# A change to a kernel

A Trainium2 kernel in raw Bass. Each change is traced through the code before it is run; then its result is given, and at the end why.

## The inputs

From the reference program:

~~~python
D_MODEL = 1024
BATCH = 1
SEQ = 1024
DEPTH = 1
N_ATT_HEADS = 4
QK_DIM = 64
V_DIM = 2 * QK_DIM
ATT_QK_WIDTH = N_ATT_HEADS * 2 * QK_DIM
ATT_WIDTH = N_ATT_HEADS * V_DIM
POOL_WINDOWS = (2, 4, 8, 16)
N_POOL_GROUPS = len(POOL_WINDOWS)
POOL_WIDTH = D_MODEL - ATT_WIDTH
POOL_GROUP_DIM = POOL_WIDTH // N_POOL_GROUPS
MIX_WIDTH = ATT_WIDTH + POOL_WIDTH
IN_WIDTH = 2 * ATT_QK_WIDTH + ATT_WIDTH + POOL_WIDTH
N_BUCKETS = 32
MAX_DISTANCE = 128
Q_BLOCK = 128
N_EXPERTS = 32
TOP_K = 4
D_FF = D_MODEL
SWIGLU_LIMIT = 7.0
SWIGLU_ALPHA = 1.702
EXPERT_BLOCK = 128
EPS = 1e-5
kernel_name = "hybrid_diffattn_pool_moe_encoder"
_drawn_inputs = setup_inputs
def setup_inputs(seed: int = 0) -> dict:
    key = jax.random.key(seed)
    ks = jax.random.split(key, 24)
    nrm = lambda k, shape, s: jax.random.normal(k, shape, jnp.float32) * s
    L, D, E, F = DEPTH, D_MODEL, N_EXPERTS, D_FF
    return {
        "x": nrm(ks[0], (BATCH, SEQ, D), 1.0),
        "rel_table": nrm(ks[1], (N_BUCKETS, N_ATT_HEADS), 0.5),
        "norm1": 1.0 + nrm(ks[2], (L, D), 0.05),
        "w_in": nrm(ks[3], (L, D, IN_WIDTH), D ** -0.5),
        "lambda_q1": nrm(ks[4], (L, QK_DIM), 0.1),
        "lambda_k1": nrm(ks[5], (L, QK_DIM), 0.1),
        "lambda_q2": nrm(ks[6], (L, QK_DIM), 0.1),
        "lambda_k2": nrm(ks[7], (L, QK_DIM), 0.1),
        "subln_g": 1.0 + nrm(ks[8], (L, V_DIM), 0.05),
        "w_pool": nrm(ks[9], (L, N_POOL_GROUPS, POOL_GROUP_DIM, POOL_GROUP_DIM), POOL_GROUP_DIM ** -0.5),
        "pool_scale": 1.0 + nrm(ks[10], (L, POOL_WIDTH), 0.1),
        "w_out": nrm(ks[11], (L, MIX_WIDTH, D), MIX_WIDTH ** -0.5),
        "norm2": 1.0 + nrm(ks[12], (L, D), 0.05),
        "w_router": nrm(ks[13], (L, D, E), D ** -0.5),
        "b_router": nrm(ks[14], (L, E), 0.01),
        "w_gate": nrm(ks[15], (L, E, D, F), D ** -0.5),
        "b_gate": nrm(ks[16], (L, E, F), 0.01),
        "w_up": nrm(ks[17], (L, E, D, F), D ** -0.5),
        "b_up": nrm(ks[18], (L, E, F), 0.01),
        "w_down": nrm(ks[19], (L, E, F, D), F ** -0.5),
        "b_down": nrm(ks[20], (L, E, D), 0.01),
        "final_norm": 1.0 + nrm(ks[21], (D,), 0.05),
    }
def setup_inputs(seed=0):
    import zlib
    import numpy as np
    out = dict(_drawn_inputs(seed))
    spreads = {}
    factors = {'b_router': 2.685, 'b_gate': 8.0, 'b_up': 22.55, 'b_down': 8.0}
    for name, (base, spread) in spreads.items():
        noise = np.random.default_rng([zlib.crc32(name.encode()), seed]).standard_normal(out[name].shape)
        drawn = base * np.exp(spread * noise) if base else spread * noise
        out[name] = __import__('jax').numpy.asarray(drawn.astype(out[name].dtype))
    for name, factor in factors.items():
        out[name] = (out[name] * factor).astype(out[name].dtype)
    return out
~~~

## The kernel

This version passes the check below. Parts that the changes do not touch are left out, as marked.

~~~python
import math
from contextlib import ExitStack
import concourse.bass as bass
from concourse import mybir
F32 = mybir.dt.float32
BF16 = mybir.dt.bfloat16
I32 = mybir.dt.int32
U32 = mybir.dt.uint32
ALU = mybir.AluOpType
ACT = mybir.ActivationFunctionType
AX_X = mybir.AxisListType.X
P = 128
SEQ = 1024
D = 1024
TT = SEQ // P
DT = D // P
HALF = 512
HEADS = 4
QK = 64
# ... lines 20 to 23 left out
BIAS_W = 1920
EXPERTS = 32
TOP_K = 4
CHUNK = 128
MAX_ITEMS = SEQ * TOP_K // CHUNK + EXPERTS
BLK = 256
UNIT = 4
KINDS = 3
TABLE = MAX_ITEMS + 3
ROW_SET = 8
ROW_SETS = EXPERTS // ROW_SET
# ... lines 35 to 41 left out
def encoder_kernel(nc, t, out):
    with ExitStack() as ctx:
        def sb(name, cols, dt=F32):
            return ctx.enter_context(nc.sbuf_tensor(name, [P, cols], dt))
        def sem(name):
            return ctx.enter_context(nc.semaphore(name))
# ... lines 48 to 50 left out
        X = sb("x", 8192)
        Z = sb("work", 19552)
        PS = ctx.enter_context(nc.psum_tensor("psum", [P, 8 * HALF], F32))
# ... lines 54 to 59 stand in the diff
        neglam = sb("neglam", 1)
        halfneg = sb("halfneg", UNIT)
# ... lines 62 to 97 left out
        prob = Z[:, 12352:12352 + SETS * 2048].rearrange("p (s m n) -> p s m n", s=SETS, m=2)
        aT = Z[:, 18528:19552].rearrange("p (k n) -> p k n", k=TT)
# ... lines 100 to 106 stand in the diff
        pick = Z[:, 6400:7424].rearrange("p (i k e) -> p i k e", i=TT, k=TOP_K)
        after = Z[:, 8448:8512].bitcast(BF16)
        ones = Z[:, 8512:8576].bitcast(BF16)
        onesf = Z[:, 8576:8704]
        diag = Z[:, 8704:8704 + 4 * TABLE]
# ... lines 112 to 117 left out
        parts_e = parts.rearrange("p (e i c) -> p e i c", e=EXPERTS, i=TT)
        parts_i = parts.rearrange("p (e i c) -> p i e c", e=EXPERTS, i=TT)
        taken = [9000]
        def small(cols):
            taken[0] += cols
            assert taken[0] <= 12288
            return Z[:, taken[0] - cols:taken[0]]
# ... lines 125 to 128 left out
        mask = small(128).bitcast(BF16).rearrange("p (i e) -> p i e", i=TT)
        over = small(7 * EXPERTS).rearrange("p (e c) -> p e c", e=EXPERTS)
        gate = small(32).rearrange("p (i k) -> p i k", i=TT)
        b_r, cnt, nit, endi, shift, onese, is_exp, ejunk, iota_e = (small(EXPERTS) for _ in range(9))
        gsum, ginv, iota_p, iota_t, missing, limits = (small(c) for c in (8, 8, 1, 1, 1, 7))
# ... lines 134 to 155 stand in the diff
        last_of, first = bounds[:, 0:TABLE], bounds[:, 2 * TABLE:]
        total = small(2)[0:1, :].bitcast(I32)
# ... lines 158 to 186 left out
        brep_d = nc.dram_tensor("bias_rows_repeated", [HEADS, P, 2048], F32)
# ... lines 188 to 244 left out
        s_lgt = sem("router_logits_ready")
        s_small2 = sem("router_in")
# ... lines 247 to 253 stand in the diff
        s_mask = sem("mask_ready")
        s_rank = sem("rank_psum")
        s_gex = sem("gate_shift_ready")
        s_ge = sem("gate_exp_ready")
# ... lines 258 to 267 stand in the diff
        s_accin = sem("residual_stored")
        s_found = sem("places_ready")
        s_dest = sem("dest_ready")
        s_gates = sem("gates_ready")
        s_parts = sem("parts_ready")
# ... lines 273 to 276 left out
        s_xtp = sem("rows_psum")
        s_xT = sem("xT_ready")
# ... lines 279 to 308 left out
        s_ldve = sem("last_item_step")
# ... lines 310 to 313 left out
        s_dve = sem("dve_step")
# ... lines 315 to 321 left out
        def proj_out(n):
            half, c = divmod(n, 16)
            cols = slice(half * HALF, (half + 1) * HALF)
# ... lines 325 to 335 left out
        def _(sp):
# ... lines 337 to 344 left out
            for dst, src in ((reltab, t["rel_table"]), (onehot, t["onehot"]),
                             (edge[:, :], t["edges"].partition_broadcast(P))):
                sp.dma_start(dst, src).then_inc(s_small, 16)
# ... lines 348 to 355 left out
            for h in range(HEADS):
                sp.wait_ge(s_proj, N_PROJ // 2 + 4 if h < 2 else N_PROJ)
                src = bass.AP(brep_d, h * P * 2048 + P - 1, [[2047, P], [1, BIAS_W]])
# ... lines 359 to 366 stand in the diff
            for n, name in enumerate(("b_gate", "b_up", "b_down")):
                sp.dma_start(brows[:, n * D:(n + 1) * D], t[name][0]).then_inc(s_brow, 16)
            wgu_d = [t[name][0].rearrange("e (k p) n -> p e k n", p=P) for name in ("w_gate", "w_up")]
            wdn_d = t["w_down"][0].rearrange("e (k p) n -> p e k n", p=P)
            def load_gu(m, half, e):
                ks = slice(4 * half, 4 * half + 4)
                src = wgu_d[m][:, e, ks, :]
                if len(src.shape) == 4:
                    src = src.rearrange("p e k n -> p (e k) n")
                sp.dma_start(wgu[:, m, ks, :], src).then_inc(s_wk[half], 16)
            def load_dn(half, e):
                ks = slice(4 * half, 4 * half + 4)
                src = wdn_d[:, e, ks, :]
                if len(src.shape) == 4:
                    src = src.rearrange("p e k n -> p (e k) n")
                sp.dma_start(wdn[:, ks, :], src).then_inc(s_wk[2 + half], 16)
            def bias_rows(b):
                for part in range(3):
                    to = slice(32 * b + part, 32 * b + part + 3 * ROW_SET - 2, 3)
                    dst = brow_sets[to, :].rearrange("p (s n) -> p s n", s=ROW_SETS)
                    for m in range(2):
                        sp.dma_start(dst[:, :, m * BLK:(m + 1) * BLK], bsrc[part, b, :, :, m, :]).then_inc(s_browin, 16)
                    sp.dma_start(dst[:, :, HALF:], dsrc[part, b % 2]).then_inc(s_browin, 16)
# ... lines 390 to 414 left out
            n_items = sp.value_load(total[0:1, 0:1], min_val=EXPERTS, max_val=MAX_ITEMS)
# ... lines 416 to 431 left out
            kind = sp.value_load(items[0:1, bass.ds(n_items + (2 * TABLE - 1), 1)], min_val=0, max_val=KINDS - 1)
# ... lines 433 to 442 left out
        def _(pl):
            step = [0]
            def link(ins):
                step[0] += 1
                ins.then_inc(s_pl, 1)
                pl.wait_ge(s_pl, step[0])
# ... lines 449 to 464 left out
            for g in range(GROUPS):
                src = pT[:, g, :]
                lo, hi = 1, SEQ + 2 * PAD
                for r in range(g + 1):
                    dst = win[:, r % 2, :]
# ... lines 470 to 474 left out
                    src = dst
# ... lines 476 to 516 left out
            def gate_parts(i):
# ... lines 518 to 526 left out
                pl.tensor_copy(parts_i[:, i, :, 5], rest).then_inc(s_parts, 1)
                pl.wait_ge(s_parts, i + 1)
# ... lines 529 to 546 left out
            n_items = pl.value_load(total[0:1, 0:1], min_val=EXPERTS, max_val=MAX_ITEMS)
            with pl.Fori(0, MAX_ITEMS) as j:
                with pl.If(j < n_items - 1):
                    gather_rows(j + 2)
                    pl.wait_ge(s_yr, UNIT * j + 2 * UNIT)
                    pl.sem_inc(s_begin, 1)
                    for b in range(UNIT):
                        pl.indirect_dma_start(acc_d[:, :], bass.IndirectOffsetOnAxis(dest[:, b:b + 1], 0),
                                              yrow[:, b * BLK:(b + 1) * BLK], None,
                                              compute_op=ALU.add).then_inc(s_yst[b], 16)
                    for b in range(UNIT):
                        pl.wait_ge(s_yst[b], 16 * j + 16)
                    pl.sem_inc(s_added, 1)
            pl.wait_ge(s_xg, n_items * 16 + 16)
# ... lines 561 to 567 stand in the diff
                                      bass.IndirectOffsetOnAxis(dest[:, b:b + 1], 0)).then_inc(s_ylast, 16)
            for lo, hi in ((0, 2), (2, 4), (4, 8)):
                pl.wait_ge(s_fss, hi)
                link(pl.tensor_scalar(fms[:, lo:hi], fsum[:, lo:hi], 1.0 / D, EPS, ALU.mult, ALU.add))
# ... lines 572 to 583 left out
        def _(act):
            for dst, src in ((grows[0:8, :], t["norm1"][0].rearrange("(a n) -> a n", n=P)),
# ... lines 586 to 588 left out
                act.dma_start(dst, src).then_inc(s_grows, 16)
# ... lines 590 to 594 left out
            for n in range(0, N_PROJ, 2):
# ... lines 596 to 607 left out
                dst, scale = proj_out(n)
# ... lines 609 to 693 left out
            def move_xT(n, q):
                act.wait_ge(s_xtp, 2 * n + (q + 1))
                act.activation(xT[:, 4 * q:4 * q + 4, :].rearrange("p k c -> p (k c)"), bank(7),
                               ACT.Copy).then_inc(s_xT, 1)
            def choose(e, of_set):
                act.activation(brow, brow_sets[:, of_set], ACT.Copy, scale=of_place[:, e]).then_inc(s_chosen, 1)
# ... lines 700 to 704 left out
            n_items = act.value_load(total[0:1, 0:1], min_val=EXPERTS, max_val=MAX_ITEMS)
            act.sem_inc(s_yr, UNIT)
            act.sem_inc(s_added, 1)
            act.sem_inc(s_aTm, 1)
            def sigmoid(j, b):
                act.wait_ge(s_gu, UNIT * j + b + 1)
                act.activation(sig[:, b, :], bank(b, BLK), ACT.Sigmoid, scale=ALPHA).then_inc(s_sig, 1)
# ... lines 712 to 720 left out
            with act.Fori(0, MAX_ITEMS) as j:
                with act.If(j < n_items - 1):
# ... lines 723 to 731 left out
                    move_xT(j + 1, 1)
# ... lines 733 to 739 stand in the diff
                                       scale=dgate[:, b:b + 1]).then_inc(s_yr, 1)
            last = act.value_load(total[0:1, 1:2], min_val=EXPERTS - 1, max_val=MAX_ITEMS - 1)
            move_xT(n_items, 0)
# ... lines 743 to 747 left out
            act.wait_ge(s_k03, n_items)
# ... lines 749 to 764 left out
        def _(dve):
            step = [0]
            def link(ins):
                step[0] += 1
                ins.then_inc(s_dve, 1)
                dve.wait_ge(s_dve, step[0])
# ... lines 771 to 773 left out
            dve.tensor_scalar(subg[:, :], gains[:, 20:21], 1.0 - LAM_INIT, None, ALU.mult).then_inc(s_gains, 1)
# ... lines 775 to 801 left out
            def proj_moves(half):
                for n in range(half * 16 + 1, half * 16 + 16, 2):
                    dve.wait_ge(s_proj, n + 1)
                    dst, scale = proj_out(n)
# ... lines 806 to 823 left out
            def logits(u, m):
# ... lines 825 to 835 left out
                at = (TT - 1 - i) * P
# ... lines 837 to 859 left out
            def residual(i):
                for q in range(2):
                    n = 2 * i + q
                    dve.wait_ge(s_y1, n + 1)
                    part = xv[:, i, q * HALF:(q + 1) * HALF]
# ... lines 865 to 867 left out
            def norm_rows(i):
# ... lines 869 to 874 left out
                dve.scalar_tensor_tensor(xn[:, i % 2, :], xv[:, i, :], rstd[:, i:i + 1], gain2, ALU.mult,
                                         ALU.mult).then_inc(s_xn, 1)
            def top_k(i):
                dve.wait_ge(s_rsum, i + 1)
                dve.tensor_tensor(logit[:, i, :], bank(6 + i % 2, EXPERTS, P), b_r, ALU.add).then_inc(s_lgt, 1)
# ... lines 880 to 885 left out
                with nc.allow_low_precision(reason="sums of one 1 at most"):
                    dve.tensor_reduce(mask[:, i, :], pick[:, i, :, :].rearrange("p k e -> p e k"), AX_X,
                                      ALU.add).then_inc(s_mask, 1)
                dve.tensor_scalar(gate[:, i, :], top[:, i, 0:TOP_K], top[:, i, 0:1], None,
                                  ALU.subtract).then_inc(s_gex, 1)
            def finish_gates(i):
                dve.wait_ge(s_ge, i + 1)
                link(dve.reciprocal(ginv[:, i:i + 1], gsum[:, i:i + 1]))
                dve.tensor_scalar(gate[:, i, :], gate[:, i, :], ginv[:, i:i + 1], None, ALU.mult).then_inc(s_gates, 1)
            def split_bias(n):
                src, cols = brows[:, n * D:(n + 1) * D], slice(n * D, (n + 1) * D)
# ... lines 897 to 900 left out
                dve.tensor_copy(biasp[0:EXPERTS, cols], src).then_inc(s_split, 1)
                dve.wait_ge(s_split, 5 * n + 1)
                dve.tensor_tensor(brest, src, biasp[0:EXPERTS, cols], ALU.subtract).then_inc(s_split, 1)
                dve.wait_ge(s_split, 5 * n + 2)
                dve.tensor_copy(bmid, brest).then_inc(s_split, 1)
                dve.tensor_copy(biasp[EXPERTS:2 * EXPERTS, cols], brest).then_inc(s_split, 1)
# ... lines 907 to 909 left out
                last = dve.tensor_copy(biasp[2 * EXPERTS:3 * EXPERTS, cols], brest)
                if n == 2:
# ... lines 912 to 919 stand in the diff
                if i < TT:
# ... lines 921 to 930 left out
            dve.scalar_tensor_tensor(slot[:, :, :], bank(5, TT * EXPERTS).rearrange("p (i e) -> p i e", i=TT), 1.0,
                                     mask[:, :, :], ALU.add, ALU.mult).then_inc(s_slot, 1)
# ... lines 933 to 935 left out
            def item_slots(chain, e, n):
                own = slot[:, :, e].rearrange("p i e -> p (i e)")
                chain(dve.scalar_tensor_tensor(col, own, last_of[:, n], own, ALU.is_le, ALU.mult))
                chain(dve.tensor_scalar(col, col, first[:, n], None, ALU.subtract))
# ... lines 940 to 975 stand in the diff
            link(dve.tensor_scalar(nit, nit, 1.0, None, ALU.add))
            link(dve.tensor_tensor_scan(endi, onese, nit, 0.0, ALU.mult, ALU.add))
            link(dve.scalar_tensor_tensor(shift, endi, -float(CHUNK), cnt, ALU.mult, ALU.add))
            link(dve.tensor_scalar(is_exp, endi, iota_p, None, ALU.is_le))
            link(dve.tensor_reduce(of_p[:, 0:1], is_exp, AX_X, ALU.add))
# ... lines 981 to 986 left out
            link(dve.scalar_tensor_tensor(of_p[:, 2:3], of_p[:, 1:2], 97.0, less, ALU.is_lt, ALU.add))
            link(dve.tensor_scalar(of_p[:, 3:4], of_p[:, 1:2], 1.0 - CHUNK, 1.0, ALU.add, ALU.max))
            for n in range(4):
                dve.tensor_scalar(diag[:, n * TABLE:(n + 1) * TABLE], ident[:, 0:TABLE], of_p[:, n:n + 1], None,
                                  ALU.mult).then_inc(s_diag, 1)
# ... lines 992 to 1024 stand in the diff
                dve.tensor_scalar(ucl[:, b, :], bank(b, BLK, BLK), LIMIT + 1.0, 1.0 - LIMIT, ALU.min,
                                  ALU.max).then_inc(s_ucl, 1)
                dve.tensor_tensor(gact[:, b, :], bank(b, BLK), sig[:, b, :], ALU.mult).then_inc(s_sg, 1)
                dve.wait_ge(s_ucl, UNIT * j + b + 1)
                dve.wait_ge(s_sg, UNIT * j + b + 1)
                dve.scalar_tensor_tensor(hid[:, b, :], gact[:, b, :], ACT_LIMIT, ucl[:, b, :], ALU.min,
                                         ALU.mult).then_inc(s_hid, 1)
            with dve.Fori(0, MAX_ITEMS) as j:
                with dve.If(j < n_items - 1):
                    local = [0]
                    def chain(ins):
                        local[0] += 1
# ... lines 1037 to 1068 stand in the diff
            for i in range(TT):
                dve.wait_ge(s_frs, i + 1)
                dve.scalar_tensor_tensor(xv[:, i, :], xv[:, i, :], frs[:, i:i + 1], gfin, ALU.mult,
                                         ALU.mult).then_inc(s_fo, 1)
            dve.wait_ge(s_dps, n_items)
            dve.wait_ge(s_ylast, 16 * UNIT)
            for b in range(UNIT):
                dve.scalar_tensor_tensor(yrow[:, b * BLK:(b + 1) * BLK], bank(4 + b // 2, BLK, (b % 2) * BLK),
                                         dgate[:, b:b + 1], ylast[:, b * BLK:(b + 1) * BLK], ALU.mult,
                                         ALU.add).then_inc(s_fy, 1)
            dve.wait_ge(s_glast, 32)
# ... lines 1080 to 1086 stand in the diff
                dve.scalar_tensor_tensor(yrow[:, b * BLK:(b + 1) * BLK], yrow[:, b * BLK:(b + 1) * BLK], lrs[:, b:b + 1],
                                         glast[:, b * BLK:(b + 1) * BLK], ALU.mult, ALU.mult).then_inc(s_lo, 1)
        @block.tensor
        def _(pe):
# ... lines 1091 to 1156 left out
            def scores(u):
# ... lines 1158 to 1160 left out
                for c in range(2):
                    for m in range(2):
                        rows = slice(m * QK, (m + 1) * QK)
# ... lines 1164 to 1225 left out
            def router(i):
# ... lines 1227 to 1229 left out
                for r in range(2):
                    for c in range(4):
                        at = (6 + i % 2) * HALF
# ... lines 1233 to 1235 left out
            def router_sum(i):
                pe.wait_ge(s_rpart, i + 1)
# ... lines 1238 to 1244 stand in the diff
                    if i == 2:
                        xn_transposes(0)
# ... lines 1247 to 1264 left out
            pe.wait_ge(s_x1, 2 * TT)
            rank(TT - 1).then_inc(s_rank, 1)
# ... lines 1267 to 1304 stand in the diff
            second = pe.value_load(items[0:1, 1:2], min_val=0, max_val=EXPERTS - 1)
# ... lines 1306 to 1319 stand in the diff
            third_expert = pe.alloc_register("third_expert")
            pe.reg_load(next_tokens, items[0:1, TABLE:TABLE + 1])
            pe.reg_load(loaded_expert, items[0:1, 0:1])
# ... lines 1323 to 1326 left out
            def item(j, e, e2, tokens):
                def bias(b):
# ... lines 1329 to 1335 left out
                    cols = P if tokens == 128 else 64 if b < 2 else 32
# ... lines 1337 to 1340 left out
                def gate_up_32(b, ks):
                    for k in ks:
                        for c in range(4):
                            out = PS[32 * c:32 * c + 32, b * HALF:(b + 1) * HALF].rearrange("p (m n) -> p m n", m=2)[:, :, 0:P]
                            at = b * HALF + c * P
                            mm = pe.matmul(out, xT[:, k, 0:32], wgu[:, :, k, at:at + P], start=False, stop=(k == DT - 1))
                    return mm
                def gate_up(b, ks):
                    if tokens == 32:
                        return gate_up_32(b, ks)
                    lo, cols, groups = (0, P, 1) if tokens == 128 else (0, 64, 2) if b < 2 and tokens > 32 else \
# ... lines 1352 to 1365 left out
                def down_bias():
# ... lines 1367 to 1376 left out
                    if tokens in (32, 96):
                        at = 4 * HALF + (2 * BLK if tokens == 96 else 0)
# ... lines 1379 to 1405 left out
                def down_rest():
                    pe.wait_ge(s_aTm, UNIT * j + 2 + 2)
                    at = 4 * HALF + 2 * BLK
# ... lines 1409 to 1418 left out
                def down_32(b, blocks=range(4)):
                    pe.wait_ge(s_aTm, UNIT * j + b + 2)
                    pe.wait_ge(s_wk[2 + b], 16 * e + 16)
                    for c in blocks:
                        for h in range(4):
                            mm = pe.matmul(PS[32 * h:32 * h + 32, 4 * HALF:4 * HALF + BLK],
                                           actT[:, 2 * b, 32 * c:32 * c + 32],
# ... lines 1426 to 1435 stand in the diff
                pe.wait_ge(s_hid, UNIT * j + UNIT)
                if tokens == 32:
                    pe.sem_inc(s_pbegin, 1)
# ... lines 1439 to 1442 left out
                mm.then_inc(s_k03, 1)
                def rows(q):
                    if q == 0:
                        pe.wait_ge(s_xg, 16 * j + 32)
# ... lines 1447 to 1454 stand in the diff
                def hidden(b):
                    transposes(b).then_inc(s_htp, 1 if b < units - 1 else UNIT - b)
                def next_item():
                    pe.reg_load(next_tokens, items[0:1, bass.ds(j + (TABLE + 1), 1)])
                    pe.reg_load(loaded_expert, items[0:1, bass.ds(j + 1, 1)])
                    pe.reg_alu(next_expert, loaded_expert, 0, ALU.max)
                    pe.reg_load(third_expert, items[0:1, bass.ds(j + 3, 1)])
                if tokens == 32:
# ... lines 1463 to 1468 stand in the diff
                    down_32(0, range(0, 2))
# ... lines 1470 to 1472 left out
                if tokens == 64:
# ... lines 1474 to 1479 stand in the diff
                    down_64(0, 0)
# ... lines 1481 to 1483 left out
                    down_64(1, 1).then_inc(s_dps, 1)
# ... lines 1485 to 1490 stand in the diff
                    hidden(1)
                    rows(1)
# ... lines 1493 to 1498 left out
                    down_rest().then_inc(s_dps, 1)
# ... lines 1500 to 1505 stand in the diff
                    gate_up_ends(3)
                    next_item()
                    hidden(2)
                    rows(1)
# ... lines 1510 to 1520 left out
            def run_item(tokens):
                with here(f"experts_{tokens}"):
                    j = pe.snap(turn, min_val=0, max_val=MAX_ITEMS - 1)
                    e = pe.snap(next_expert, min_val=0, max_val=EXPERTS - 1)
                    e2 = pe.snap(third_expert, min_val=0, max_val=EXPERTS - 1)
# ... lines 1526 to 1547 left out
def kernel(**inputs):
# ... lines 1549 to 1558 left out
    at = np.concatenate([np.arange(8), np.arange(SEQ - 8, SEQ)])
    edges = []
    for w in (2, 4, 8, 16):
        lo, hi = np.maximum(at - w // 2, 0), np.minimum(at - w // 2 + w - 1, SEQ - 1)
        edges.append(1.0 / (hi - lo + 1))
    edges = np.concatenate(edges)[None, :].astype(np.float32)
    p, b = np.arange(P)[:, None], np.arange(UNIT)[None, :]
# ... lines 1566 to 1577 stand in the diff
    share[:, :, 0, UNIT] = EPS
# ... lines 1579 to 1594 left out
~~~

## The check

Each version is built for the chip and then run in the instruction-level simulator with its race detector on. The run must end, and the outputs must be finite and agree with the reference within bounds. A version can fail by a data race, a semaphore race, a deadlock, NaN or inf, wrong values, a read of memory that it has not written, or a refusal by the build. The simulator fills memory that was never written with NaN and refuses most reads of bytes that still belong to an earlier tile.

## Change 1, to the kernel above

~~~diff
--- before.py
+++ after.py
@@ -54,6 +54,11 @@
         xv = X[:, :].rearrange("p (t d) -> p t d", t=TT)
         def bank(b, n=HALF, at=0):
             return PS[:, b * HALF + at:b * HALF + at + n]
+        def index_out(b):
+            return bank(b, CHUNK, BLK)
+        rows_out, next_out = bank(6, 3, 400), bank(6, 1, 404)
+        second_rows_out = bank(5, 3, 400)
+        places_out = bank(6, 2 * UNIT, 408).rearrange("p (b c) -> p b c", c=2)
         ident = sb("ident", P)
         gains = sb("gains", 24)
         subg = sb("subg", 1)
@@ -100,7 +105,6 @@
         xn = Z[:, 0:2048].rearrange("p (b n) -> p b n", b=2)
         h2T = Z[:, 2048:4096].rearrange("p (b k n) -> p b k n", b=2, k=DT)
         w_r = Z[:, 4096:4352].rearrange("p (k e) -> p k e", k=DT)
-        spreadf = Z[:, 4352:5120]
         gain2 = Z[:, 5120:6144]
         junk2 = Z[:, 7424:8448]
         rparts = Z[:, 6144:6400].rearrange("p (b c) -> p b c", b=2)
@@ -134,22 +138,22 @@
         of_p, ofc, less = (small(c) for c in (4, 1, 1))
         iota_c = small(CHUNK)
         pickT = small(512).bitcast(BF16).rearrange("p (i c) -> p i c", i=TT)
-        gpick = Z[:, taken[0] - 512:taken[0] - 512 + TOP_K * EXPERTS].rearrange("p (k e) -> p k e", k=TOP_K)
+        gpick = small(TOP_K * EXPERTS).rearrange("p (k e) -> p k e", k=TOP_K)
         pick0 = small(512).bitcast(BF16).rearrange("p (i c) -> p i c", i=TT)
-        spread = small(384).bitcast(BF16).rearrange("p (r c) -> p r c", r=6)
+        sel = small(8).bitcast(BF16)
+        parts_own = small(24).bitcast(BF16).rearrange("p (i c) -> p i c", i=TT)
         onesb = small(64).bitcast(BF16)
         col = small(8)
         idx = small(1).bitcast(U32)
-        new, empty, keep0 = small(1), small(1), small(1)
-        idxb = small(4).bitcast(BF16)
-        found = small(8).rearrange("p (a b) -> p a b", a=2)
-        lost = small(4)
-        later, nextitem = small(8), small(8)
+        new, empty = small(1), small(1)
+        parts_now, parts_next = (small(CHUNK // 2).bitcast(BF16) for _ in range(2))
+        found, lost, later = small(4), small(4), small(8)
         dest = small(4).bitcast(U32)
         dgate = small(4)
-        tables = small(24 + 2 * EXPERTS)
+        tables = small(40 + 2 * EXPERTS)
         place, away, of_row = tables[:, 0:12], tables[:, 12:24], tables[:, 24:24 + EXPERTS]
         of_place = tables[:, 24 + EXPERTS:24 + 2 * EXPERTS]
+        sel_rows = tables[:, 24 + 2 * EXPERTS:]
         items = small(3 * TABLE)[0:1, :].bitcast(I32)
         ends = small(EXPERTS)[0:1, :].bitcast(I32)
         bounds = Z[:, 17536:17536 + 3 * TABLE]
@@ -247,7 +251,7 @@
         s_gain2 = sem("second_gain_in")
         s_brow = sem("bias_in_rows")
         s_tabin = sem("tables_in")
-        s_spread = sem("spread_ready")
+        s_sel = sem("selection_ready")
         s_split = sem("bias_parts_step")
         s_biasp = sem("bias_parts_ready")
         s_c2 = sem("router_constants_ready")
@@ -258,10 +262,12 @@
         s_tab = sem("tables_ready")
         s_wk = sems("weights_in", 4)
         s_pick = sem("pick_ready")
+        s_own = sem("expert_parts_ready")
         s_ips0 = sem("first_rows_psum")
         s_ips = sem("index_psum")
         s_idxb = sem("index_parts_ready")
-        s_rps = sem("spread_psum")
+        s_gps2 = sem("next_rows_psum")
+        s_rps = sem("places_psum")
         s_idx = sem("index_ready")
         s_xg = sem("rows_gathered")
         s_begin = sem("indirect_begun")
@@ -359,8 +365,7 @@
                 sp.dma_start(bias[:, h, :], src).then_inc(s_bias[h], 16)
             sp.dma_start(w_out[:, :, :], t["w_out"][0].rearrange("(c p) n -> p c n", p=P)).then_inc(s_wout, 16)
             sp.wait_ge(s_o, UNITS)
-            sp.dma_start(tables[:, :], t["tables"][:, 0:24 + 2 * EXPERTS]).then_inc(s_tabin, 16)
-            sp.dma_start(spreadf, t["tables"][:, 24 + 2 * EXPERTS:]).then_inc(s_tabin, 16)
+            sp.dma_start(tables[:, :], t["tables"]).then_inc(s_tabin, 16)
             sp.dma_start(gain2, t["norm2"].partition_broadcast(P)).then_inc(s_gain2, 16)
             sp.dma_start(w_r[:, :, :], t["w_router"][0].rearrange("(k p) e -> p k e", p=P)).then_inc(s_small2, 16)
             sp.dma_start(b_r, t["b_router"][0:1, :].partition_broadcast(P)).then_inc(s_small2, 16)
@@ -561,7 +566,7 @@
             pl.wait_ge(s_k03, n_items)
             pl.sem_inc(s_begin, 1)
             pl.memset(lsq[:, UNIT:UNIT + 1], 1.0).then_inc(s_one, 1)
-            pl.wait_ge(s_dest, n_items + 1)
+            pl.wait_ge(s_dest, n_items)
             pl.sem_inc(s_begin, 1)
             for b in range(UNIT):
                 pl.indirect_dma_start(ylast[:, b * BLK:(b + 1) * BLK], None, acc_d[:, :],
@@ -733,7 +738,7 @@
                     move_hidden(j, 3)
                     act.wait_ge(s_biased, j + 1)
                     choose(bass.ds(follower, 1), bass.ds(follower // ROW_SET * (2 * HALF), 2 * HALF))
-                    act.wait_ge(s_dest, j + 2)
+                    act.wait_ge(s_dest, j + 1)
                     act.wait_ge(s_dps, j + 1)
                     for b in range(UNIT):
                         act.activation(yrow[:, b * BLK:(b + 1) * BLK], bank(4 + b // 2, BLK, (b % 2) * BLK), ACT.Copy,
@@ -912,8 +917,9 @@
                     last.then_inc(s_biasp, 1)
             dve.wait_ge(s_small2, 32)
             dve.wait_ge(s_c2, 10)
-            dve.wait_ge(s_tabin, 32)
-            dve.tensor_copy(spread.rearrange("p r c -> p (r c)"), spreadf).then_inc(s_spread, 1)
+            dve.wait_ge(s_tabin, 16)
+            dve.memset(index_out(6), 0.0).then_inc(s_sel, 1)
+            dve.tensor_copy(sel, sel_rows).then_inc(s_sel, 1)
             for i in range(TT + 2):
                 if 1 <= i < TT:
                     norm_rows(i - 1)
@@ -940,36 +946,29 @@
             def compare(dst=pickT):
                 dve.tensor_tensor(dst, iota_c.unsqueeze(1).to_broadcast([P, TT, CHUNK]),
                                   col.unsqueeze(2).to_broadcast([P, TT, CHUNK]), ALU.is_equal).then_inc(s_pick, 1)
+            def own_parts(e):
+                return dve.tensor_copy(parts_own.rearrange("p i c -> p (i c)"),
+                                       parts_e[:, e, :, :].rearrange("p e i c -> p (e i c)"))
             def row_numbers(chain, src):
-                chain(dve.tensor_reduce(new, src, AX_X, ALU.add))
-                chain(dve.scalar_tensor_tensor(empty, new, 1.0, missing, ALU.is_lt, ALU.mult))
-                chain(dve.scalar_tensor_tensor(new, new, -1.0, empty, ALU.add, ALU.add))
+                chain(dve.scalar_tensor_tensor(empty, src, 1.0, missing, ALU.is_lt, ALU.mult))
+                chain(dve.scalar_tensor_tensor(new, src, -1.0, empty, ALU.add, ALU.add))
                 dve.tensor_copy(idx, new).then_inc(s_idx, 1)
-            def index_parts(n):
-                src = bank(5 if isinstance(n, int) and n == 1 else 6, 6, BLK)
-                if isinstance(n, int) and n == 0:
-                    dve.tensor_scalar(idxb[:, 0:6], src, keep0, None, ALU.mult).then_inc(s_idxb, 1)
-                else:
-                    dve.tensor_copy(idxb[:, 0:6], src).then_inc(s_idxb, 1)
-                dve.wait_ge(s_idxb, n + 1)
-            def places(chain, n, kind):
-                dve.wait_ge(s_rps, n + 1)
-                src = PS[:, bass.ds(kind * 24 + (6 * HALF + BLK + 8), 24)]
-                chain(dve.tensor_reduce(found.rearrange("p a b -> p b a"),
-                                        src.rearrange("p (b a c) -> p b a c", b=UNIT, a=2), AX_X, ALU.add))
-                chain(dve.scalar_tensor_tensor(lost, found[:, 0, :], 1.0, away[:, bass.ds(kind * 4, 4)],
+            def first_row_numbers(src):
+                link(dve.tensor_reduce(new, src, AX_X, ALU.add))
+                row_numbers(link, new)
+            def places(chain, kind):
+                chain(dve.scalar_tensor_tensor(lost, places_out[:, :, 0], 1.0, away[:, bass.ds(kind * 4, 4)],
                                                ALU.is_lt, ALU.mult))
-                chain(dve.scalar_tensor_tensor(found[:, 0, :], found[:, 0, :], float(UNIT),
+                chain(dve.scalar_tensor_tensor(found, places_out[:, :, 0], float(UNIT),
                                                place[:, bass.ds(kind * 4, 4)], ALU.mult, ALU.add))
-                chain(dve.tensor_tensor(later[:, 0:4], found[:, 0, :], lost, ALU.add))
-                dve.tensor_copy(later[:, 4:8], found[:, 1, :]).then_inc(s_found, 1)
-                dve.wait_ge(s_found, n + 1)
+                dve.tensor_tensor(later[:, 0:4], found, lost, ALU.add).then_inc(s_found, 1)
+                dve.tensor_copy(later[:, 4:8], places_out[:, :, 1]).then_inc(s_found, 1)
             compare(pick0)
             finish_gates(TT - 1)
             dve.wait_ge(s_rank, 2)
             link(dve.tensor_copy(cnt, bank(4, EXPERTS)))
             dve.wait_ge(s_ips0, 1)
-            row_numbers(link, bank(6, 3, BLK))
+            first_row_numbers(rows_out)
             link(dve.tensor_tensor(over, cnt.unsqueeze(2).to_broadcast([P, EXPERTS, 7]),
                                    limits.unsqueeze(1).to_broadcast([P, EXPERTS, 7]), ALU.is_gt))
             link(dve.tensor_reduce(nit, over, AX_X, ALU.add))
@@ -992,33 +991,30 @@
             dve.tensor_copy(ends, endi[0:1, :]).then_inc(s_tab, 1)
             link(dve.tensor_copy(total[0:1, 0:1], endi[0:1, EXPERTS - 1:EXPERTS]))
             link(dve.tensor_scalar(total[0:1, 1:2], endi[0:1, EXPERTS - 1:EXPERTS], -1.0, None, ALU.add))
-            def shift_places(n):
-                dve.tensor_copy(nextitem, later).then_inc(s_dest, 1)
-                dve.wait_ge(s_dest, n + 1)
             dve.wait_ge(s_tps, 1)
             dve.tensor_copy(items, PS[0:1, 3 * HALF:3 * HALF + 3 * TABLE]).then_inc(s_tab, 1)
             dve.tensor_copy(bounds, bank(3, 3 * TABLE, TABLE)).then_inc(s_tab, 1)
             dve.wait_ge(s_tab, 3)
             dve.sem_inc(s_hid, UNIT)
-            link(dve.tensor_scalar(keep0, iota_p, last_of[:, 0:1], None, ALU.is_lt))
+            dve.sem_inc(s_found, 2)
             e1 = dve.value_load(items[0:1, 1:2], min_val=0, max_val=EXPERTS - 1)
             item_slots(link, bass.ds(e1, 1), slice(1, 2))
+            compare()
+            dve.wait_ge(s_ips0, 2)
+            first_row_numbers(second_rows_out)
             dve.wait_ge(s_parts, TT)
-            compare()
+            own_parts(bass.ds(e1, 1)).then_inc(s_own, 1)
             dve.wait_ge(s_ips, 1)
-            index_parts(0)
+            dve.scalar_tensor_tensor(parts_now, iota_c, last_of[:, 0:1], index_out(6), ALU.is_lt,
+                                     ALU.mult).then_inc(s_idxb, 1)
             dve.wait_ge(s_ips, 2)
-            dve.wait_ge(s_rps, 1)
-            index_parts(1)
-            row_numbers(link, idxb[:, 0:3])
-            kind0 = dve.value_load(items[0:1, 2 * TABLE:2 * TABLE + 1], min_val=0, max_val=KINDS - 1)
-            places(link, 0, kind0)
-            shift_places(0)
+            dve.tensor_copy(parts_next, index_out(5)).then_inc(s_idxb, 1)
             e2 = dve.value_load(items[0:1, 2:3], min_val=0, max_val=EXPERTS - 1)
             item_slots(link, bass.ds(e2, 1), slice(2, 3))
+            own_parts(bass.ds(e2, 1)).then_inc(s_own, 1)
             compare()
             LOOP0 = step[0]
-            PER = 11
+            PER = 8
             n_items = dve.value_load(total[0:1, 0:1], min_val=EXPERTS, max_val=MAX_ITEMS)
             def unit(j, b):
                 dve.wait_ge(s_sig, UNIT * j + b + 1)
@@ -1037,32 +1033,42 @@
                         ins.then_inc(s_dve, 1)
                         dve.wait_ge(s_dve, j * PER + (LOOP0 + local[0]))
                     e3 = dve.value_load(items[0:1, bass.ds(j + 3, 1)], min_val=0, max_val=EXPERTS - 1)
-                    kind = dve.value_load(items[0:1, bass.ds(j + (2 * TABLE + 1), 1)], min_val=0, max_val=KINDS - 1)
-                    places(chain, j + 1, kind)
+                    kind = dve.value_load(items[0:1, bass.ds(j + 2 * TABLE, 1)], min_val=0, max_val=KINDS - 1)
+                    dve.wait_ge(s_rps, j + 1)
+                    places(chain, kind)
+                    dve.wait_ge(s_ips, j + 3)
+                    chain(dve.tensor_copy(parts_now, parts_next))
+                    dve.tensor_copy(parts_next, index_out(6)).then_inc(s_idxb, 1)
                     for b in range(UNIT):
-                        if b == 0:
-                            dve.wait_ge(s_ips, j + 3)
-                            index_parts(j + 2)
                         unit(j, b)
                     dve.wait_ge(s_xtp, 2 * j + 3)
-                    row_numbers(chain, idxb[:, 0:3])
+                    dve.wait_ge(s_gps2, j + 1)
+                    row_numbers(chain, next_out)
+                    dve.wait_ge(s_found, 2 * j + 4)
                     dve.wait_ge(s_added, j + 1)
-                    chain(dve.tensor_copy(dest, nextitem[:, 0:4]))
-                    chain(dve.tensor_copy(dgate, nextitem[:, 4:8]))
-                    shift_places(j + 1)
+                    chain(dve.tensor_copy(dest, later[:, 0:4]))
+                    dve.tensor_copy(dgate, later[:, 4:8]).then_inc(s_dest, 1)
                     item_slots(chain, bass.ds(e3, 1), bass.ds(j + 3, 1))
+                    own_parts(bass.ds(e3, 1)).then_inc(s_own, 1)
                     compare()
                     assert local[0] == PER
             last = dve.value_load(total[0:1, 1:2], min_val=EXPERTS - 1, max_val=MAX_ITEMS - 1)
-            dve.wait_ge(s_rps, n_items + 1)
-            dve.sem_inc(s_found, 1)
+            kind = dve.value_load(items[0:1, bass.ds(n_items + (2 * TABLE - 1), 1)], min_val=0, max_val=KINDS - 1)
+            ended = [0]
+            def last_step(ins):
+                ended[0] += 1
+                ins.then_inc(s_ldve, 1)
+                dve.wait_ge(s_ldve, ended[0])
+            dve.wait_ge(s_rps, n_items)
+            places(last_step, kind)
+            dve.wait_ge(s_ips, n_items + 2)
+            dve.sem_inc(s_idxb, 1)
             unit(last, 0)
             unit(last, 1)
+            dve.wait_ge(s_found, 2 * n_items + 2)
             dve.wait_ge(s_added, n_items)
-            dve.tensor_copy(dest, nextitem[:, 0:4]).then_inc(s_ldve, 1)
-            dve.tensor_copy(dgate, nextitem[:, 4:8]).then_inc(s_ldve, 1)
-            dve.wait_ge(s_ldve, 2)
-            dve.sem_inc(s_dest, 1)
+            last_step(dve.tensor_copy(dest, later[:, 0:4]))
+            dve.tensor_copy(dgate, later[:, 4:8]).then_inc(s_dest, 1)
             unit(last, 2)
             unit(last, 3)
             dve.wait_ge(s_gfin, 16)
@@ -1080,7 +1086,7 @@
             dve.wait_ge(s_ltps, 1)
             dve.tensor_tensor(lprod, bank(7, 3 * (UNIT + 1)).unsqueeze(1).to_broadcast([P, UNIT, 3 * (UNIT + 1)]), share,
                               ALU.mult).then_inc(s_ldve, 1)
-            dve.wait_ge(s_ldve, 3)
+            dve.wait_ge(s_ldve, ended[0] + 1)
             dve.tensor_reduce(ltot, lprod, AX_X, ALU.add).then_inc(s_lms, 1)
             dve.wait_ge(s_lrs, 1)
             for b in range(UNIT):
@@ -1238,7 +1244,7 @@
                 pe.matmul(bank(6 + i % 2, EXPERTS, P), rparts[:, i % 2, :], of_row, start=True,
                           stop=True).then_inc(s_rsum, 1)
             pe.wait_ge(s_small2, 32)
-            pe.wait_ge(s_tabin, 32)
+            pe.wait_ge(s_tabin, 16)
             for i in range(2, TT + 2):
                 if i < TT:
                     out_proj(2 * i)
@@ -1267,38 +1273,30 @@
             for i in range(TT):
                 mm = pe.matmul(bank(4, EXPERTS), ones, mask[:, i, :], start=(i == 0), stop=(i == TT - 1))
             mm.then_inc(s_rank, 1)
-            def index(n, e, width=6, picks=pickT, at=6):
-                pe.wait_ge(s_pick, max(n, 0) + 1 if isinstance(n, int) else n + 1)
+            def first_rows(n, e, picks, dst):
+                pe.wait_ge(s_pick, n + 1)
                 for i in range(TT):
-                    mm = pe.matmul(bank(at, width, BLK), picks[:, i, :],
-                                   parts_e[:, e, i, 0:width].rearrange("p e c -> p (e c)"),
+                    mm = pe.matmul(dst, picks[:, i, :], parts_e[:, e, i, 0:3].rearrange("p e c -> p (e c)"),
                                    start=(i == 0), stop=(i == TT - 1))
-                return mm
+                mm.then_inc(s_ips0, 1)
+            def index(n, own=parts_own, picks=pickT, at=6):
+                pe.wait_ge(s_pick, n + 1)
+                if not isinstance(n, int) or n > 0:
+                    pe.wait_ge(s_own, n)
+                for r in range(2):
+                    for g in range(4):
+                        i = 4 * r + g
+                        mm = pe.matmul(index_out(at)[32 * g:32 * g + 6, :],
+                                       own[:, i, :], picks[:, i, :], start=(r == 0), stop=(r == 1))
+                mm.then_inc(s_ips, 1)
             def row_transposes(q):
                 for c in range(4):
                     k = 4 * q + c
                     mm = pe.transpose(bank(7, P, c * P), xg[:, k * P:(k + 1) * P], ident[:, :])
                 mm.then_inc(s_xtp, 1)
-            def spread_index(n):
-                pe.wait_ge(s_idxb, n + 1)
-                def rows(r, kind, b, reps=1):
-                    src = idxb[:, 0:6]
-                    if reps > 1:
-                        src = src.unsqueeze(1).to_broadcast([P, reps, 6])
-                    dst = bank(6, 6 * reps, BLK + 8 + 24 * kind + 6 * b)
-                    if reps > 1:
-                        dst = dst.rearrange("p (b c) -> p b c", b=reps)
-                    return pe.matmul(dst, spread[:, r, :], src, start=True, stop=True)
-                rows(0, 0, 0, 4)
-                rows(1, 1, 0, 2)
-                rows(4, 1, 2)
-                rows(5, 1, 3)
-                for b in range(UNIT):
-                    mm = rows(2 + b, 2, b)
-                mm.then_inc(s_rps, 1)
             pe.wait_ge(s_tokid, 3)
             pe.wait_ge(s_lgt, TT)
-            index(-1, slice(0, 1), 3, picks=pick0).then_inc(s_ips0, 1)
+            first_rows(0, slice(0, 1), pick0, rows_out)
             pe.wait_ge(s_diag, 4)
             pe.matmul(bank(3, 4 * TABLE), onesf, diag, start=True, stop=True).then_inc(s_tps, 1)
             pe.wait_ge(s_tab, 3)
@@ -1306,14 +1304,13 @@
             n_items = pe.value_load(total[0:1, 0:1], min_val=EXPERTS, max_val=MAX_ITEMS)
             pe.wait_ge(s_xg, 16)
             row_transposes(0)
-            pe.wait_ge(s_idx, 1)
-            pe.wait_ge(s_parts, TT)
-            index(0, slice(0, 1), picks=pick0).then_inc(s_ips, 1)
+            first_rows(1, bass.ds(second, 1), pickT, second_rows_out)
             pe.wait_ge(s_xT, 1)
             row_transposes(1)
-            index(1, bass.ds(second, 1), at=5).then_inc(s_ips, 1)
-            pe.wait_ge(s_spread, 1)
-            spread_index(0)
+            pe.wait_ge(s_parts, TT)
+            pe.wait_ge(s_sel, 2)
+            index(0, parts_e[:, 0, :, :], pick0)
+            index(1, at=5)
             next_tokens = pe.alloc_register("next_tokens")
             loaded_expert = pe.alloc_register("loaded_expert")
             next_expert = pe.alloc_register("next_expert")
@@ -1426,10 +1423,29 @@
                                            wdn[:, 4 * b + c, h * BLK:(h + 1) * BLK], start=False,
                                            stop=(4 * b + c == DT - 1))
                     return mm
+                def place_of(blocks, slots, cols):
+                    n = slots.stop - slots.start
+                    for g in range(P // n):
+                        mm = pe.matmul(places_out[n * g:n * g + n, blocks, :].rearrange("p b c -> p (b c)"),
+                                       parts_now[:, slots], sel[:, cols], start=True, stop=True)
+                    return mm
+                def own_places():
+                    if tokens == 128:
+                        mm = place_of(slice(0, 4), slice(0, 128), slice(0, 8))
+                    if tokens == 96:
+                        place_of(slice(0, 2), slice(0, 64), slice(0, 4))
+                        mm = place_of(slice(2, 4), slice(64, 96), slice(6, 10))
+                    if tokens == 64:
+                        mm = place_of(slice(0, 4), slice(0, 64), slice(4, 12))
+                    if tokens == 32:
+                        mm = place_of(slice(0, 4), slice(0, 32), slice(6, 14))
+                    mm.then_inc(s_rps, 1)
+                def next_rows():
+                    pe.wait_ge(s_idxb, j + 3)
+                    pe.wait_ge(s_idx, j + 2)
+                    pe.matmul(next_out, parts_next, sel[:, 0:1], start=True, stop=True).then_inc(s_gps2, 1)
                 units = 2 if tokens == 32 else {64: 2, 96: 3, 128: 4}[tokens]
                 pe.wait_ge(s_aTm, UNIT * j + 1)
-                pe.wait_ge(s_found, j + 1)
-                spread_index(j + 1)
                 pe.wait_ge(s_chosen, j + 1)
                 pe.wait_ge(s_xT, 2 * j + 1)
                 pe.wait_ge(s_wk[0], 32 * e + 32)
@@ -1447,8 +1463,10 @@
                     pe.wait_ge(s_xT, 2 * j + 2 + q)
                     row_transposes(q)
                 rows(0)
-                pe.wait_ge(s_found, j + 2)
-                index(j + 2, bass.ds(e2, 1)).then_inc(s_ips, 1)
+                pe.wait_ge(s_idxb, j + 2)
+                pe.wait_ge(s_found, 2 * j + 2)
+                own_places()
+                index(j + 2)
                 pe.wait_ge(s_wk[1], 32 * e + 32)
                 def gate_up_ends(b):
                     gate_up(b, range(4, DT)).then_inc(s_gu, 1 if b < units - 1 else UNIT - b)
@@ -1463,6 +1481,7 @@
                     gate_up_ends(0)
                     gate_up_ends(1)
                     next_item()
+                    next_rows()
                     hidden(0)
                     rows(1)
                     down_bias()
@@ -1474,6 +1493,7 @@
                     gate_up_ends(0)
                     gate_up_ends(1)
                     next_item()
+                    next_rows()
                     hidden(0)
                     rows(1)
                     down_bias()
@@ -1485,6 +1505,7 @@
                 if tokens == 96:
                     gate_up_ends(0)
                     gate_up_ends(1)
+                    next_rows()
                     hidden(0)
                     gate_up_ends(2)
                     next_item()
@@ -1500,6 +1521,7 @@
                 if tokens == 128:
                     gate_up_ends(0)
                     gate_up_ends(1)
+                    next_rows()
                     hidden(0)
                     gate_up_ends(2)
                     hidden(1)
@@ -1566,12 +1588,13 @@
     halves = np.where(b < 2, 2 * (p // 64) + b, p // 32)
     block = np.stack([b + 0 * p, halves, p // 32 + 0 * b], 1)
     slots = np.stack([p + 0 * b, np.where(b < 2, p % 64, 32 * b + p % 32), 32 * b + p % 32], 1)
-    spread = np.stack([np.arange(P), np.arange(P) % 64] + [32 * n + np.arange(P) % 32 for n in range(UNIT)])
-    spread = (np.arange(P)[:, None, None] == spread[None, :, :]).reshape(P, 6 * P)
+    part = np.arange(P)[:, None] % 32
+    sel = np.concatenate([np.tile(np.concatenate([part < 3, (part >= 3) & (part < 6)], 1), (1, UNIT)),
+                          np.zeros((P, 2 * UNIT))], 1)
     of_row = np.arange(P)[:, None] % EXPERTS == np.arange(EXPERTS)[None, :]
     of_place = np.arange(P)[:, None] % EXPERTS // 3 == np.arange(EXPERTS)[None, :] % ROW_SET
     tables = np.concatenate([(block - UNIT).reshape(P, 12), (UNIT * (SEQ + slots) + UNIT).reshape(P, 12), of_row,
-                             of_place, spread], 1).astype(np.float32)
+                             of_place, sel], 1).astype(np.float32)
     same = np.concatenate([p % n == np.arange(P)[None, :] % n for n in (64, 32)], 1).astype(np.float32)
     gain = inputs["final_norm"].reshape(UNIT, BLK)[block.transpose(1, 0, 2)].reshape(KINDS * P, D)
     share = np.zeros((KINDS, UNIT, 3, UNIT + 1), np.float32)
~~~

### Trace

1. Hunks in order.
 - PSUM names: `index_out(b)` is bank b cols 256..384. In bank 6, `rows_out` is 400..403, `next_out` 404 and `places_out` 408..416. `second_rows_out` is bank 5 cols 400..403.
 - SBUF: `spreadf`, `spread`, `keep0`, `idxb` and `nextitem` go. `gpick` gets its own columns. `sel`, `parts_own`, `parts_now` and `parts_next` appear, and `tables` grows to 104.
 - Semaphores: `s_sel`, `s_own` and `s_gps2` are added. `s_rps` and `s_found` change meaning. `s_tabin` counts to 16.
 - SP and Pool: one tables DMA; `s_dest` waits for `n_items`. ACT waits for `j + 1`.
 - DVE: memset of `index_out(6)`, copy of `sel`, new `places`, `own_parts` and row numbers, `PER = 8`, and a new tail.
 - PE: `first_rows`, transposed `index`, `own_places` and `next_rows`.
 - Host: `sel` replaces `spread` in the tables.

2. Space. Added columns: 128 + 8 + 24 + 128 + 16 = 304. Removed: 384 + 1 + 4 + 4 + 8 = 401. The `small` total falls by 97, so `assert taken[0] <= 12288` holds.

3. Do the table widths agree? `sel_rows` is `tables[:, 88:]`, 16 columns. The host builds 2·4 + 8 = 16, and `small(8)` as bf16 gives 16. `parts_own` has 48 elements = 8·6. All fit.

4. Is the transposed index arithmetic right? For g = 0..3, `own[:, i, :]` (128 by 6) against `picks[:, i, :]` (128 by 128) fills six rows at partitions 32g with i = g and then i = 4 + g. The Trainium skill's PSUM page says a starting matmul clears the bank only on the quadrants written, so the four interleaved groups do not disturb one another. A slot matches one token, so the bf16 copy holds single parts and loses nothing. Contracting with `sel` sums rows 0..2 into the token and rows 3..5 into the gate.

5. Do unwritten rows carry NaN? Rows 6..31 of each quadrant meet zero columns, which is harmless only for finite data. Bank 6 has `dve.memset(index_out(6), 0.0)`. Bank 5 cols 256..384 get no memset. Their earlier writers in projection and attention are left out, so this stays a small open risk.

6. Places by kind. For 128 tokens, `sel[:, 0:8]` fills four blocks. For 96, blocks 0..1 take slots 0..63 twice; blocks 2..3 take slots 64..95 with cols 6..10, so block 3 is zero. For 64, cols 4..12 fill blocks 0 and 1 only. For 32, cols 6..14 fill block 0 only. This agrees with the host's `slots`, and zero is taken as lost by `ALU.is_lt` against 1.0. The mask for item 0 moves from `iota_p` rows to `iota_c` columns, matching the transpose.

7. Start sequence. `compare(pick0)` gives pick 1, and `first_rows(0)` gives `s_ips0` 1. The DVE reads `rows_out` and later reaches `s_tab` 3. PE then waits `s_xg` 16 and runs `first_rows(1)` after pick 2. Could the second `idx` copy overwrite indices under gather 0? `s_ips0` 2 follows PE's `s_xg` 16, so gather 0 has landed. `own_parts(e1)` gives own 1 after the bank 5 read has been waited for by `link`, and `index(1, at=5)` needs own 1. No cycle appears.

8. Loop counts. For j = 0, `index(2)` needs pick 3 and own 2, both produced before the loop, and gives ips 3, which the DVE awaits as `j + 3`. `next_rows` needs idxb 3 and idx 2: idxb 3 comes from this trip's copy and idx 2 from before. For j = 5 the figures are pick 8, own 7, ips 8, idxb 8, idx 7. Last, j = n-1: idxb n+2 = 2 + (n-1) + the `sem_inc`; idx n+1; found 2n+2 = 2 + 2n; dest n. `PER` is 2 (places) + 1 + 2 + 1 + 2 = 8. All counts close.

9. Buffer reuse. `parts_now` is rewritten after `s_rps` j+1, when PE has finished reading it. `parts_next` is rewritten after the previous trip's `s_gps2`, and its copy into `parts_now` is chained. `parts_own` and `pickT` are rewritten after `s_ips` j+3. These are ordered.

10. Bank 6 between PE and DVE inside one item. PE issues:
 `pe.wait_ge(s_found, 2 * j + 2)`, `own_places()`, `index(j + 2)`.
 `own_places` ends with `mm.then_inc(s_rps, 1)`. `index` then waits only for pick j+3 and own j+2. For j = 0 these are 3 and 2, available before the loop; for later trips they come from the end of the DVE's previous trip, before its `places` of this trip. Meanwhile the DVE does `dve.wait_ge(s_rps, j + 1)` and `places(chain, kind)`, which reads `places_out` four times in bank 6 on 128 partitions. Only afterwards does it wait for `s_ips` j+3. So what keeps the read of cols 408..416 apart from eight matmuls writing cols 256..384 of the same bank?

11. Following that question: `s_found` 2j+2 is the value before this trip's `places`; this trip's reads raise it to 2j+4. For j = 0, the initial `dve.sem_inc(s_found, 2)` already satisfies it. Nothing else lies between `own_places` and `index`. The removed code had `pe.wait_ge(s_found, j + 2)` directly before `index(j + 2)`, with `s_found` raised after the DVE's reads, so this wait lost its function. The bytes are disjoint, but the PSUM page says a TensorE write and a VectorE read on one bank and quadrant collide at any columns. `index` writes in all four quadrants and the read covers all four. The increment fires as eight more matmuls follow, so overlap is expected in time too.

12. The remaining bank 6 reads. `parts_next` reads after ips j+3, and `next_rows` waits for idxb j+3; gate matmuls use other banks. The `next_out` read against `own_places` of item j+1: `rows(0)` there waits `s_xg` 16(j+1)+32, a gather that needs idx j+3, raised after that read. This is ordered. The bank of the hidden transposes is left out, so their conflict with the late `next_out` read cannot be judged. The last item repeats the step 10 pattern through `last_step`.

13. Weighing. Values, counts and space come out right, and no deadlock is seen. The unguarded pair of `index(j + 2)` writes and `places` reads in bank 6 is met at item 0 on ordinary schedules. It ranks above the possible stale data in bank 5. The forecast is a PSUM bank conflict reported as a race; the doubt is how the detector treats disjoint columns.

Verdict before the run: it fails with a data race (chance of passing: 27 in 100).

### Result

The version failed with a data race.

~~~text
PsumBankConflict: PSUM bank conflict (core 0): DVE READ(psum) and the earlier PE WRITE(psum) both use PSUM bank 6, partitions 0-31, and nothing orders them: the earlier instruction is PE instruction #1407 and engine DVE is only synchronized with PE instructions through #1402.
Prior Instruction I-5061 :  PE Matmult out=[dt.float32@psum_set+3328:[[4096, 6], [1, 128]]] in=[dt.bfloat16@work_set+21008:[[39104, 128], [1, 128]], dt.bfloat16@work_set+22840:[[39104, 128], [1, 6]]] start_tensor_calc=False stop_tensor_calc=True tile_size=(128, 32) tile_position=(0, 0) 
Current Instruction I-2878 : DVE TensorScalarPtr out=[dt.float32@work_set+11639:[[19552, 128], [1, 4]]] in=[dt.float32@psum_set+3480:[[4096, 128], [2, 4]], 1, dt.float32@work_set:R[DVE_tmp_2885][[19552, 128], [1, 4]]] op0=AluOpType.is_lt reverse0=False op1=AluOpType.mult reverse1=False apply_transpose=False is_tensor_scalar_addr=False is_scalar_tensor_tensor=True is_tensor_tensor_scan=False negate_second_output=False  update:S[dve_step]++1
~~~

## Trying a fix

Step 11 found it: `index(j + 2)` (PE #1407, writing psum_set+3328) is unordered with the `places` read at +3480, DVE being synchronized only through #1402. The reader must first await `s_ips`, likewise in the tail; the tail's `sem_inc` and late `next_out` read need the same care.

~~~diff
--- before.py
+++ after.py
@@ -1036,13 +1036,13 @@
                     kind = dve.value_load(items[0:1, bass.ds(j + 2 * TABLE, 1)], min_val=0, max_val=KINDS - 1)
                     dve.wait_ge(s_rps, j + 1)
+                    dve.wait_ge(s_ips, j + 3)
                     places(chain, kind)
-                    dve.wait_ge(s_ips, j + 3)
                     chain(dve.tensor_copy(parts_now, parts_next))
                     dve.tensor_copy(parts_next, index_out(6)).then_inc(s_idxb, 1)
-                    for b in range(UNIT):
-                        unit(j, b)
                     dve.wait_ge(s_xtp, 2 * j + 3)
                     dve.wait_ge(s_gps2, j + 1)
                     row_numbers(chain, next_out)
+                    for b in range(UNIT):
+                        unit(j, b)
                     dve.wait_ge(s_found, 2 * j + 4)
                     dve.wait_ge(s_added, j + 1)
@@ -1061,10 +1061,10 @@
                 dve.wait_ge(s_ldve, ended[0])
             dve.wait_ge(s_rps, n_items)
+            dve.wait_ge(s_ips, n_items + 2)
             places(last_step, kind)
-            dve.wait_ge(s_ips, n_items + 2)
+            dve.wait_ge(s_found, 2 * n_items + 2)
             dve.sem_inc(s_idxb, 1)
             unit(last, 0)
             unit(last, 1)
-            dve.wait_ge(s_found, 2 * n_items + 2)
             dve.wait_ge(s_added, n_items)
             last_step(dve.tensor_copy(dest, later[:, 0:4]))
~~~

`index(j + 2)` needs only earlier picks and parts, so the earlier wait cannot deadlock; `PER` stays 8. `next_rows` precedes `hidden(0)`, so its result can be read before the units, clear of hidden transposes that likely share bank 6. In the tail, `s_found` now shows the places read complete before PE may write again. The remaining risk is a left-out wait closing a cycle through `s_gps2`, or another hidden bank conflict; passing is likelier than not. Chance of passing: 76 in 100.

The patched version passed the check.

The run bears out the reported fault; the patched version was not run on a chip. The patch cures it by waiting for `s_ips` before `places`, giving up the overlap of those reads with `index`. "must first await `s_ips`" is too strong: PE could wait for `s_found` at `2 * j + 4` before `index` instead. Moving `row_numbers` rests on left-out hidden transposes and holds `unit(j, 0)` behind `next_rows`; neither it nor the tail's wait was tested alone.

## Why change 1 failed

The deciding rule is in the Trainium skill's PSUM page: two engines may not use one bank and quadrant at once, disjoint columns included. Before the change, `pe.wait_ge(s_found, j + 2)` directly before `index` held PE until the DVE had read the places. The page reports errors and wrong read data, so a run on a chip would be harmed when the accesses overlap (not run).

The trace in hindsight. The forecast was right. Steps 10 and 11 decided it, naming both accesses and the `s_found` wait that had lost its function.

Step 10 has one false count: it says the DVE "reads `places_out` four times". `places` reads it three times: for `lost`, for `found` and for `later[:, 4:8]`; the sum into `later[:, 0:4]` reads SBUF only.

The result settles step 13's doubt: the checker does count disjoint columns of one bank. Step 5's doubt about bank 5 is settled for this check: the patched version still copies `index_out(5)` without a memset and passes, and a NaN there would have survived the zeros of `sel`. Step 5 misnames those zeros: rows 6..31 of each quadrant meet zero rows of `sel`, not zero columns. The writers of those columns stay left out.

Step 12 rightly saw the same pattern in the tail, which the patched version closes too. The trace did not ask whether `dve.sem_inc(s_idxb, 1)` there could fire before the last `places_out` read ended. No run reported that, nor the late `next_out` read that step 12 left open.

To carry over. When two matmul groups write one PSUM bank and quadrant and another engine's read there is released after the first, check that the reader waits for the second group too, or that the second group waits for the reads. Check by bank and quadrant, not by column.
